# A change to a kernel

A Trainium2 kernel in raw Bass. Each change is traced through the code before it is run; then its result is given, and at the end why.

## The inputs

From the reference program:

~~~python
D_MODEL = 1024
BATCH = 1
SEQ = 256
DEPTH = 1
CTX_LEN = 256
GRID_W = 64
GDN_HEADS = 8
GDN_DK = 64
GDN_DV = 64
SSD_HEADS = 8
SSD_HEADDIM = 64
SSD_GROUPS = 2
SSD_STATE = 128
CONV_W = 5
CHUNK = 64
N_EXPERTS = 32
TOP_K = 4
D_EXPERT = 1024
SWIGLU_LIMIT = 7.0
SWIGLU_ALPHA = 1.702
MOE_BLOCK = 256
EPS = 1e-6
GDN_QK = GDN_HEADS * GDN_DK
GDN_V = GDN_HEADS * GDN_DV
GDN_CONV_CH = 2 * GDN_QK + GDN_V
GDN_COLS = GDN_CONV_CH + GDN_V + 4 * GDN_HEADS
SSD_INNER = SSD_HEADS * SSD_HEADDIM
SSD_BC = SSD_GROUPS * SSD_STATE
SSD_CONV_CH = SSD_INNER + 2 * SSD_BC
SSD_COLS = SSD_CONV_CH + SSD_INNER + 2 * SSD_HEADS
IN_COLS = GDN_COLS + SSD_COLS
D_MIX = GDN_V + SSD_INNER
kernel_name = "hybrid_gdn_ssd_moe_diffusion_layer"
~~~

The reference program's inputs, by name, type and shape:

~~~text
x: float32 [1, 256, 1024]
c: float32 [1, 1024]
ctx: float32 [1, 256, 1024]
c_ctx: float32 [1024]
w_ada: float32 [1, 1024, 6144]
b_ada: float32 [1, 6144]
norm_pre_mix: float32 [1, 1024]
norm_post_mix: float32 [1, 1024]
norm_pre_ffn: float32 [1, 1024]
norm_post_ffn: float32 [1, 1024]
w_in: float32 [1, 1024, 3632]
gdn_conv_w: float32 [1, 5, 1536]
gdn_A_log: float32 [1, 2, 8]
gdn_dt_bias: float32 [1, 2, 8]
gdn_norm_w: float32 [1, 64]
ssd_conv_w: float32 [1, 5, 1024]
ssd_conv_b: float32 [1, 1024]
ssd_A_log: float32 [1, 2, 8]
ssd_dt_bias: float32 [1, 2, 8]
ssd_D: float32 [1, 8]
ssd_norm_w: float32 [1, 512]
w_out: float32 [1, 1024, 1024]
w_router: float32 [1, 1024, 32]
b_router: float32 [1, 32]
w_gate: float32 [1, 32, 1024, 1024]
b_gate: float32 [1, 32, 1024]
w_up: float32 [1, 32, 1024, 1024]
b_up: float32 [1, 32, 1024]
w_down: float32 [1, 32, 1024, 1024]
b_down: float32 [1, 32, 1024]
~~~

## The kernel

This version passes the check below. Parts that the changes do not touch are left out, as marked.

~~~python
from contextlib import ExitStack
import concourse.bass as bass
from concourse import mybir
F32 = mybir.dt.float32
BF16 = mybir.dt.bfloat16
I32 = mybir.dt.int32
ALU = mybir.AluOpType
ACT = mybir.ActivationFunctionType
AX = mybir.AxisListType
P = 128
D = 1024
KT = D // P
CTX = SEQ = 256
ROWS, GRID_W = 4, 64
H = 8
C = 64
# ... lines 17 to 19 left out
SLOT = 64
MAX_MORE = SEQ * TOP_K // SLOT - 1
LIMIT, ALPHA = 7.0, 1.702
BIG = 1e30
# ... lines 24 to 33 stand in the diff
    for name, n in (("ident", 128), ("tri", 256), ("neg", 256), ("same", 128), ("row", 256),
                    ("qmask", 5 * 256), ("m1t", 256), ("pick", 2), ("first", 32), ("rowb", 128),
                    ("before", 128), ("ones", 128), ("slots", 128), ("iota32", 32),
                    ("eps", 1), ("lnq", 1), ("zero", 1), ("eye96", 32), ("k16", 16)):
# ... lines 38 to 41 left out
class Book:
    def __init__(self, old=None):
        self.old = old.new if old else {}
        self.per_old = old.per if old else {}
        self.new, self.per, self.dry = {}, {}, old is None
class Lane:
    def __init__(self, sems, book, name):
        self.sems, self.book, self.name = sems, book, name
        self.sem, self.n, self.turn, self.per = None, 0, None, 1
    def stage(self, name):
        self.sem_name = f"{self.name}_{name}"
        self.sem, self.n, self.turn = self.sems(self.sem_name), 0, None
    def mark(self, *step):
        self.n += 1
        if step:
            key = (self.name,) + step
            assert self.book.new.get(key, (self.sem_name,))[0] == self.sem_name, step
            self.book.new[key] = (self.sem_name, self.n)
        return self.sem, 1
    def own(self):
        return self.sem, self.n if self.turn is None else self.turn * self.per + self.n
    def at(self, who, *step, back=0):
        name, value = self.book.old.get((who,) + step) or self.book.new.get((who,) + step) or (f"{who}_dry", 1)
        assert self.book.dry or (who,) + step in self.book.old, (who, step)
        if name in self.book.per_old:
            value = (self.turn - back) * self.book.per_old[name] + value
        return self.sems(name), value
    def open_loop(self):
        self.per = self.book.per_old.get(self.sem_name, 1)
        return self.sem, self.per
    def begin_turn(self, turn):
        self.turn, self.n = turn, 0
    def end_turn(self):
        self.book.per[self.sem_name] = self.n
def view(ap, *dims):
    names = "abcdef"[:len(dims)]
    if len(dims) == 1:
        return ap
    return ap.rearrange(f"p ({' '.join(names)}) -> p {' '.join(names)}",
                        **{n: d for n, d in zip(names[:-1], dims[:-1])})
def lay_out_sbuf():
    at = {}
# ... lines 84 to 88 left out
        assert base <= ARENA, (base, items)
        return base
    keep = put(0, ("const", NCONST), ("x", 2 * D), ("rows", 4 * D), ("cols", 8 + 20 * 5 + 8),
               ("small", 720), ("gates", 2300))
# ... lines 93 to 99 stand in the diff
    s = put(ops, ("mix", 2 * D), ("sDT", 2 * 512), ("sMT", 16 * 128), ("xw", 8 * 512), ("SS", 2 * 4 * 512), ("SSt", 2 * 512),
            ("yt", 4 * 512), ("mixT", KT * 256), ("wout", KT * D))
    e = put(keep, ("h", 2 * D), ("hp", 3 * D), ("wr", 256), ("bias", 3 * 512), ("acc", 2 * D), ("hid", 6 * 512))
# ... lines 103 to 107 left out
def layer_program(nc, book, x, ctx, consts, cc, b_ada, w_ada, wfm, wz, wsm, cols, small, wrow, w_out, w_router,
                  w_gate, w_up, w_down, b_gate, b_up, b_down, out):
    stack = ExitStack()
    with stack:
        arena = stack.enter_context(nc.sbuf_tensor("arena", [P, ARENA], F32))
        intab = stack.enter_context(nc.sbuf_tensor("intab", [1, 16], I32))
        ps = [stack.enter_context(nc.psum_tensor(f"bank{i}", [P, 512], F32))[:, :] for i in range(8)]
# ... lines 115 to 119 left out
        def area(name, lo=0, n=None):
            base, size = AT[name]
            n = size - lo if n is None else n
            assert lo + n <= size, name
            return arena[:, base + lo:base + lo + n]
        def const(name, lo=0, n=None):
            base, size = CONSTS[name]
            return area("const", base + lo, size - lo if n is None else n)
# ... lines 128 to 133 left out
        rows = view(area("rows"), 4, D)
# ... lines 135 to 140 left out
        kT = view(area("kT"), 4, 512)
        qT = view(area("qT"), 4, 256)
        bT = view(area("bT"), 2, 512)
        cT = view(area("cT"), 2, 256)
        k_tm, v_tm, xs_tm = (view(area(n), 4, 512) for n in ("k_tm", "v_tm", "xs_tm"))
        b_tm = view(area("b_tm"), 4, 256)
        zs = view(area("z"), 4, 512)
        ctx_in = view(area("z"), 2, D)
        xmT = view(area("xmT"), KT, 768)
        modp, modq = area("modp"), area("modq")
        ada = view(area("ada"), 2, KT, 512)
# ... lines 152 to 158 stand in the diff
        g_at = [0]
        def gates(*dims):
            n = 1
# ... lines 162 to 168 left out
        ssq = gates(16)
# ... lines 170 to 172 left out
        tsp = gates(3, 4, 32)
# ... lines 174 to 192 left out
        SS = view(area("SS"), 4, 2, 512)
# ... lines 194 to 201 left out
        bias = area("bias").bitcast(BF16).rearrange("p (m d) -> p m d", m=3)
# ... lines 203 to 236 left out
        more_e = route(16)
        more_b = route(16)
        table = route(16)
# ... lines 240 to 245 stand in the diff
        def barrier(eng, me, name):
            for other in ("pe", "act", "dve", "pool", "sp"):
                if other != me.name:
# ... lines 249 to 252 left out
        def _(sp):
            L = lane("sp")
            ready = {}
            def load(name, dst, src):
                n = ready[name] = ready.get(name, 0) + 1
                sp.dma_start(dst, src).then_inc(sems(f"in_{name}"), 16)
# ... lines 259 to 265 left out
            def load_ada(use):
                load(f"ada{use % 2}", ada[:, use % 2], w_ada_v[:, :, use * 512:use * 512 + 512])
            def load_bada(use):
                if use:
                    sp.wait_ge(*L.at("pe", "ada", use - 1))
                load("bada", bada[0:1, :], b_ada[:, use * 512:use * 512 + 512])
# ... lines 272 to 276 left out
            load_bada(1)
            for i in range(2):
                load(f"win{i}", area("win", i * 1024, 1024), wfm[i])
            for use in (2, 3):
                sp.wait_ge(*L.at("pe", "slot", use - 2))
                load_ada(use)
                load_bada(use)
            for m in range(2):
                sp.wait_ge(*L.at("pe", "slot", 2 + m))
                load(f"ada{m}", ada[:, m], wz[m])
            load("wrow", area("rows", 0, 3 * D), wrow)
# ... lines 288 to 297 stand in the diff
                sp.nop().then_inc(*L.mark("end", st))
                barrier(sp, L, st)
            load("wout", wout, w_out.rearrange("(k p) n -> p k n", p=P))
            L.stage("ssd")
            sp.wait_ge(*L.own())
            sp.nop().then_inc(*L.mark("end", "ssd"))
            barrier(sp, L, "ssd")
            load("wr", area("wr"), w_router)
            for part in range(3):
                for m, b in enumerate((b_gate, b_up, b_down)):
                    load("bias", view(area("hid"), 3, D)[32 * part:32 * part + 32, m, :], b)
# ... lines 309 to 311 left out
            def pieces(turn, expert):
                L.begin_turn(turn)
                for n, (m, j) in enumerate(order):
                    sp.wait_ge(*L.at("pe", "piece", n, back=1))
                    src = halves[m][bass.ds(expert, 1), :, 2 * j:2 * j + 2, :].rearrange("e p k n -> p (e k) n")
                    sp.dma_start(ring[:, n], src).then_inc(sems(f"in_ring{n}"), 16)
# ... lines 318 to 320 left out
            sp.wait_ge(*L.at("dve", "table"))
            n_more = sp.value_load(intab[0:1, 15:16], min_val=0, max_val=MAX_MORE)
            with sp.Fori(0, MAX_MORE) as k:
                with sp.If(n_more > k):
                    expert = sp.value_load(intab[0:1, bass.ds(k, 1)], min_val=0, max_val=E_N - 1)
                    pieces(k + E_N + 1, expert)
            L.turn = None
            for t in range(2):
                sp.wait_ge(*L.at("dve", "out", t))
                sp.dma_start(out[t * P:t * P + P, :], hm[:, t]).then_inc(sems("stored"), 16)
            sp.wait_ge(sems("stored"), 32)
        @block.tensor
        def _(pe):
            L = lane("pe")
            mm = nc.tensor.matmul
            L.stage("proj")
# ... lines 337 to 343 stand in the diff
                    g = k % 4
                    last = mm(ps[bank][32 * g:32 * g + 32, :], sct[:, k, :], ada[:, use % 2, k, :],
                              start=(k < 4 and g > 0), stop=(k >= 4))
                last.then_inc(*L.mark("ada", use))
                book.new[("pe", "slot", use)] = book.new[("pe", "ada", use)]
            pe.wait_ge(*L.at("in", "const", 1))
            pe.wait_ge(*L.at("dve", "sct"))
            for use in range(4):
                ada_chunk(use, use % 2)
            pe.wait_ge(*L.at("act", "mod", 3))
# ... lines 354 to 357 left out
            for n, t in enumerate((2, 3, 0, 1)):
                pe.wait_ge(*L.at("dve", "xh", t))
# ... lines 360 to 367 left out
            pe.wait_ge(*L.at("in", "wsm", 1))
# ... lines 369 to 375 left out
            last.then_inc(*L.mark("sm"))
            for m in range(2):
                for t in range(2):
# ... lines 379 to 385 stand in the diff
                    last.then_inc(*L.mark("zt", m, t))
                book.new[("pe", "z", m)] = book.new[("pe", "zt", m, 1)]
            def cumulate():
# ... lines 389 to 394 left out
                last = mm(ps[6][:, 128:256], const("same"), gA.rearrange("p t c -> p (t c)"), start=True, stop=True)
                last.then_inc(*L.mark("cum"))
            def spread_last():
                pe.wait_ge(*L.at("act", "egl"))
                for half in range(2):
                    last = mm(ps[6][:, 256 + 128 * half:384 + 128 * half], const("row", 128 * half, 128),
                              egl.rearrange("p t c -> p (t c)"), start=True, stop=True)
                last.then_inc(*L.mark("eglb"))
            def fm(i):
                kind, j, both = FM[i]
                pe.wait_ge(*L.at("in", f"win{i % 2}", i // 2 + 1))
# ... lines 406 to 412 stand in the diff
                    else:
                        cols_ = xmT[:, k, 0:512] if both else xmT[:, k, 256:512]
                    dst = ps[i % 2][:, 0:512 if both else 256]
                    if both:
                        dst = view(dst, 2, 256)
                        if kind not in ("xs", "b"):
# ... lines 419 to 441 stand in the diff
            for i in range(NFM + 1):
                if i < NFM:
# ... lines 444 to 464 stand in the diff
            L.stage("delta")
            groups = [(t, hp) for t in range(NT) for hp in range(4)]
            def bank(g, which):
                return ps[4 * (g % 2) + which]
# ... lines 469 to 612 left out
            for n in range(7):
                pe.wait_ge(*L.at("pool", "xw"))
                for d in range(2):
                    t, half = divmod(n if d == 0 else 4 * (n // 4) + 3 - n % 4, 2)
                    r = slice(64 * half, 64 * half + 64)
                    bk = 2 + 2 * (n % 2) + d
# ... lines 619 to 745 left out
        def _(act):
            L = lane("act")
            f = nc.scalar.activation
            def xt_out(L, f, t, n):
# ... lines 750 to 753 left out
                for k in range(KT):
                    src = ps[4 + 2 * (n % 2) + k // 4][:, (k % 4) * 128:(k % 4) * 128 + 128]
                    f(xmT[:, k, base:base + 128], src, ACT.Identity, scale=a1[:, k, j:j + 1], bias=modc[:, k, j:j + 1]).then_inc(*L.mark("xmT", t))
            def rsqrt_of(L, f, step, t, src, tmp, dst):
                act.wait_ge(*L.at("dve", step, t))
                act.wait_ge(*L.own())
                f(tmp, src, ACT.Ln, scale=1.0 / D, bias=const("eps")).then_inc(*L.mark())
                act.wait_ge(*L.own())
                f(dst, tmp, ACT.Exp, scale=-0.5).then_inc(*L.mark("r1", t))
# ... lines 763 to 765 left out
            f(newt[:, 0, :], cin, ACT.Exp, scale=-1.0).then_inc(*L.mark("ec"))
            act.wait_ge(*L.at("in", "small", 1))
            f(nega, a_log, ACT.Exp).then_inc(*L.mark("eA"))
            for t in (2, 3, 0, 1):
                if t >= 2:
                    act.wait_ge(*L.at("in", "x", 1))
                    src = xin[:, t - 2]
                else:
                    act.wait_ge(*L.at("in", "ctx", 1))
                    src = ctx_in[:, t]
                act.wait_ge(*L.own())
                f(area("conv"), src, ACT.Square, accum_out=ssq[:, t:t + 1]).then_inc(*L.mark("ssq", t))
                act.wait_ge(*L.own())
                act.wait_ge(*L.at("in", "const", 1))
                f(ssq[:, 4 + t:5 + t], ssq[:, t:t + 1], ACT.Ln, scale=1.0 / D, bias=const("eps")).then_inc(*L.mark())
                act.wait_ge(*L.own())
                f(ssq[:, 8 + t:9 + t], ssq[:, 4 + t:5 + t], ACT.Exp, scale=-0.5).then_inc(*L.mark("rstd0", t))
                if t == 2:
                    for use in range(4):
                        act.wait_ge(*L.at("pe", "ada", use))
                        f(modp[:, 512 * use:512 * use + 512], ps[use % 2][:, :], ACT.Copy).then_inc(*L.mark("mod", use))
                if t != 2:
                    n = (3, 0, 1).index(t)
# ... lines 789 to 791 left out
            f(sm.rearrange("p a b -> p (a b)"), ps[3][:, 0:192], ACT.Copy).then_inc(*L.mark("sm"))
            act.wait_ge(*L.own())
            f(beta, sm[:, :, 0:16], ACT.Exp, scale=-1.0).then_inc(*L.mark("eb"))
# ... lines 795 to 828 stand in the diff
            for i in range(NFM + 1):
                if i < NFM:
                    kind, j, both = FM[i]
                    act.wait_ge(*L.at("pe", "fm", i))
# ... lines 833 to 854 stand in the diff
            L.stage("delta")
            groups = [(t, hp) for t in range(NT) for hp in range(4)]
            def bank(g, which):
                return ps[4 * (g % 2) + which]
            for g in range(0, 16, 2):
                pair = (g, g + 1)
                for h_ in pair:
                    act.wait_ge(*L.at("dve", "rel", h_))
                    f(DT[:, h_ % 2], DT[:, h_ % 2], ACT.Exp).then_inc(*L.mark("DT", h_))
                for h_ in pair:
                    act.wait_ge(*L.at("pe", "X2", h_))
                    act.wait_ge(*L.own())
                    f(X[:, h_ % 2], view(bank(h_, 1)[:, :], 4, 128), ACT.Copy).then_inc(*L.mark("X", h_, LEVELS[0]))
                for z in LEVELS:
                    for h_ in pair:
                        if z < LEVELS[-1]:
                            act.wait_ge(*L.at("pe", "XQ", h_, z))
                            act.wait_ge(*L.own())
                            f(X[:, h_ % 2], view(bank(h_, 1)[:, :], 4, 128), ACT.Copy).then_inc(*L.mark("X", h_, 2 * z))
                        act.wait_ge(*L.at("pe", "QX", h_, z))
                        act.wait_ge(*L.own())
                        f(XT[:, h_ % 2], view(bank(h_, 2)[:, :], 4, 128), ACT.Copy).then_inc(*L.mark("XT", h_, 2 * z))
                for h_ in pair:
                    t, hp = groups[h_]
                    act.wait_ge(*L.at("pe", "W", h_))
                    f(WT[:, t, hp], view(bank(h_, 1)[:, 0:256], 2, 128), ACT.Copy, scale=-1.0).then_inc(*L.mark("WT", h_))
            act.wait_ge(*L.own())
            for t in range(2):
                act.wait_ge(*L.at("dve", "Oss", t))
                f(ssq[:, 8 * t:8 * t + 8], ngrp[:, t, 0:8], ACT.Ln, scale=1.0 / C, bias=const("eps")).then_inc(*L.mark())
                act.wait_ge(*L.own())
                f(ngrp[:, t, 8:16], ssq[:, 8 * t:8 * t + 8], ACT.Exp, scale=-0.5).then_inc(*L.mark("Or", t))
# ... lines 887 to 891 left out
            for g in range(8):
                act.wait_ge(*L.at("dve", "srel", g))
                f(sDT[:, g % 2], sDT[:, g % 2], ACT.Exp).then_inc(*L.mark("sDT", g))
            for t in range(2):
                act.wait_ge(*L.at("dve", "Yss", t))
                act.wait_ge(*L.own())
                f(ssq[:, 4 * t:4 * t + 2], ngrp[:, t, 0:2], ACT.Ln, scale=1.0 / 256, bias=const("eps")).then_inc(*L.mark())
                act.wait_ge(*L.own())
                f(ngrp[:, t, 2:4], ssq[:, 4 * t:4 * t + 2], ACT.Exp, scale=-0.5).then_inc(*L.mark("Yr", t))
            for n, (m, t) in enumerate(((0, 0), (0, 1), (1, 0), (1, 1))):
                act.wait_ge(*L.at("pe", "mixT", m, t))
                src = view(ps[5 + n % 2][:, :], 4, 128)
                if m == 0:
                    f(mixT[:, 0:4, 128 * t:128 * t + 128], src, ACT.Copy).then_inc(*L.mark("mixT", m, t))
                else:
                    for k in range(4):
                        dst = mixT[:, 4 + k, :].rearrange("p (r w) -> p w r", r=ROWS)[:, 32 * t:32 * t + 32, :]
# ... lines 909 to 975 left out
        def _(dve):
# ... lines 977 to 992 left out
            v.memset(pad.rearrange("p a b c -> p (a b c)"), 0.0).then_inc(*L.mark("padz"))
# ... lines 994 to 996 left out
            v.reciprocal(newt[:, 0, :], newt[:, 0, :]).then_inc(*L.mark())
            dve.wait_ge(*L.own())
            dve.wait_ge(*L.at("in", "cc", 1))
            v.tensor_tensor(newt[:, 1, :], area("sc", 0, 16), newt[:, 0, :], ALU.mult).then_inc(*L.mark())
            dve.wait_ge(*L.own())
            v.memset(area("sc"), 0.0).then_inc(*L.mark())
# ... lines 1003 to 1006 left out
            for n, t in enumerate((2, 3, 0, 1)):
# ... lines 1008 to 1011 left out
                if t >= 2:
                    v.tensor_scalar(xh, xin[:, t - 2], r, None, ALU.mult).then_inc(*L.mark("xh", t))
                else:
                    dve.wait_ge(*L.at("in", "ctx", 1))
                    v.tensor_scalar(xh, ctx_in[:, t], r, None, ALU.mult).then_inc(*L.mark("xh", t))
# ... lines 1017 to 1027 left out
            v.reciprocal(beta, beta).then_inc(*L.mark())
            for t in range(NT):
                v.tensor_tensor(sp_[:, t], sm[:, t, 16:48], dt_b, ALU.add).then_inc(*L.mark())
            dve.wait_ge(*L.own())
            v.scalar_tensor_tensor(out=tsp[:, 0], in0=sp_, scalar=-1.0, in1=sp_, op0=ALU.mult, op1=ALU.max).then_inc(*L.mark("absy"))
# ... lines 1033 to 1039 stand in the diff
            dve.wait_ge(*L.own())
            v.tensor_tensor(tsp[:, 1], tsp[:, 1], gA, ALU.add).then_inc(*L.mark())
            dve.wait_ge(*L.own())
            v.reciprocal(tsp[:, 1], tsp[:, 1]).then_inc(*L.mark())
            dve.wait_ge(*L.own())
            v.tensor_tensor(tsp[:, 1], tsp[:, 1], tsp[:, 2], ALU.mult).then_inc(*L.mark())
            dve.wait_ge(*L.own())
            v.tensor_tensor(tsp[:, 1], tsp[:, 1], gA, ALU.add).then_inc(*L.mark())
            dve.wait_ge(*L.own())
            v.tensor_tensor(tsp[:, 1], tsp[:, 1], tsp[:, 0], ALU.mult).then_inc(*L.mark())
            dve.wait_ge(*L.own())
            v.scalar_tensor_tensor(out=sp_, in0=sp_, scalar=0.0, in1=tsp[:, 1], op0=ALU.max, op1=ALU.add).then_inc(*L.mark())
# ... lines 1052 to 1075 stand in the diff
                    if tap == 0:
                        if wi >= 12:
                            v.tensor_scalar(dst, src, convw[:, wi, 0:1], convb[:, wi - 12:wi - 11], ALU.mult, ALU.add).then_inc(*L.mark())
                        else:
                            v.tensor_scalar(dst, src, convw[:, wi, 0:1], None, ALU.mult).then_inc(*L.mark())
                    else:
# ... lines 1082 to 1094 stand in the diff
                        for t in range(NT):
                            v.tensor_copy(Gc[:, t].rearrange("p (k d h) -> p k d h", k=2, d=2)[:, :, d, :],
                                                view(ps[6][:, d * 64 + t * 16:d * 64 + t * 16 + 16], 2, 8)).then_inc(*L.mark())
# ... lines 1098 to 1123 stand in the diff
            L.stage("delta")
            groups = [(t, hp) for t in range(NT) for hp in range(4)]
            def bank(g, which):
                return ps[4 * (g % 2) + which]
            def decay(g):
# ... lines 1129 to 1132 left out
                for u in range(4):
                    par, d = divmod(u, 2)
# ... lines 1135 to 1207 left out
            for t in range(2):
# ... lines 1209 to 1211 left out
                for d in range(2):
                    for par in range(2):
                        e_ = eG[:, 2 + t, 8 * d + par:8 * d + 8:2].unsqueeze(2).broadcast_to([P, 4, C])
                        dst = (o_ if d == 0 else tmp).rearrange("p (a b c) -> p a b c", a=4, b=2)[:, :, par, :]
# ... lines 1216 to 1255 left out
            for n in range(7):
                for d in range(2):
                    dve.wait_ge(*L.at("pe", "BX", n, d))
                    dst = SS[:, n - 3, d] if n >= 3 else SSt[:, d]
# ... lines 1260 to 1295 left out
            for t in range(2):
# ... lines 1297 to 1301 left out
                for c_ in range(2):
                    s_ = slice(512 * c_, 512 * c_ + 512)
# ... lines 1304 to 1337 left out
            for t in range(2):
# ... lines 1339 to 1352 left out
                for k in range(TOP_K):
                    dst = (chosen[:, t], gate[:, t]) if k == 0 else (oneh[:, t], rtmp[:, t])
# ... lines 1355 to 1395 left out
            def block_of_rows(turn, expert, before=None):
# ... lines 1397 to 1411 left out
                v.tensor_scalar(selb[0:96, :], const("ones", 0, 64)[0:96, :], const("eye96")[0:96, bass.ds(expert, 1)], None, ALU.mult).then_inc(*L.mark("selb"))
# ... lines 1413 to 1423 left out
                v.reciprocal(hid[:, 4], hid[:, 4]).then_inc(*L.mark())
# ... lines 1425 to 1427 left out
                for t in range(2):
                    dve.wait_ge(*L.at("pe", "back", t))
                    dve.wait_ge(*L.own())
                    for c_ in range(2):
                        s_ = slice(512 * c_, 512 * c_ + 512)
                        v.tensor_tensor(acc[:, t, s_], acc[:, t, s_], ps[3 + c_][:, :], ALU.add).then_inc(*L.mark("acc", t))
# ... lines 1434 to 1446 left out
            for t in range(2):
                dve.wait_ge(*L.at("act", "r3", t))
                r = refine(newt[:, t, 10:11], newt[:, t, 8:9], newt[:, t, 11:13], 1.0 / D)
                v.scalar_tensor_tensor(out=acc[:, t], in0=acc[:, t], scalar=r, in1=rows[:, 2], op0=ALU.mult, op1=ALU.mult).then_inc(*L.mark())
# ... lines 1451 to 1453 left out
        def _(pool):
            L = lane("pool")
            g_ = nc.gpsimd
            L.stage("proj")
            pool.wait_ge(*L.at("act", "xmT", 3))
            for r in range(ROWS):
# ... lines 1460 to 1488 stand in the diff
            L.stage("delta")
            for half in range(2):
                r = slice(64 * half, 64 * half + 64)
                for t in range(NT):
                    for d in range(2):
                        n = step_of(2 * t + half, d)
                        pool.wait_ge(*L.own())
                        g_.tensor_copy(betaS[r, n], beta[r, t, 8 * d:8 * d + 8]).then_inc(*L.mark("betaS"))
            for par in range(2):
                r = slice(64 * par, 64 * par + 64)
                for c_ in range(8):
                    for d in range(2):
                        pool.wait_ge(*L.own())
                        g_.tensor_copy(eglS[r, step_of(c_, d), d], eglb[r, c_ % 2, c_ // 2, 8 * d + par:8 * d + 8:2]).then_inc(*L.mark("eglS"))
            def keg(g):
# ... lines 1504 to 1506 left out
                for d in range(2):
                    e_ = eG[:, t, 8 * d + 2 * hp:8 * d + 2 * hp + 2].unsqueeze(2).broadcast_to([P, 2, C])
                    pool.wait_ge(*L.own())
                    g_.tensor_tensor(keG[:, g % 2, d], view(k_tm[:, t, 128 * hp:128 * hp + 128], 2, C), e_, ALU.mult).then_inc(*L.mark("keG", g))
            def unit_diagonal(g):
# ... lines 1512 to 1519 left out
                for par in range(2):
                    pool.wait_ge(*L.own())
                    g_.tensor_tensor(XT[:, b, 2 * par:2 * par + 2], MT[:, b, 2 * par:2 * par + 2], m1t, ALU.mult).then_inc(*L.mark("X2T", g))
            parts = [(t, d, half) for t in range(NT) for d in range(2) for half in range(2)]
            for g in range(0, 16, 2):
# ... lines 1525 to 1528 left out
                for t, d, half in parts[g:g + 2]:
# ... lines 1530 to 1532 left out
                    g_.tensor_tensor(view(kdS[r, step_of(2 * t + half, d)], H, C), view(k_tm[r, t], H, C), e_, ALU.mult).then_inc(*L.mark("kdS"))
# ... lines 1534 to 1560 left out
            for n in range(1, 7):
                for d in range(2):
                    c_ = n if d == 0 else 4 * (n // 4) + 3 - n % 4
                    src = SS[:, n - 4, d] if n >= 4 else SSt[:, d]
                    dst = SS[:, n - 3, d] if n >= 3 else SSt[:, d]
# ... lines 1566 to 1581 left out
def kernel(**inputs):
# ... lines 1583 to 1596 left out
    wsm = k_tiles(np.concatenate([w_in[:, 2048:2080], w_in[:, 2080 + 1536:2080 + 1552]], axis=1))
# ... lines 1598 to 1603 left out
    wrow = np.concatenate([all_rows(a[n][0]) for n in ("norm_post_mix", "norm_pre_ffn", "norm_post_ffn")], axis=1)
# ... lines 1605 to 1612 left out
    book = None
    for _ in range(2):
# ... lines 1615 to 1617 left out
        book = Book(book)
        layer_program(nc, book, out=out, **aps)
    result = run_bass_kernel_spmd(nc, [{f"in_{k}": v for k, v in arrays.items()}], core_ids=[0])
    return result.results[0]["out_0"].reshape(1, SEQ, D)
def constants(np):
    p, q = np.arange(P)[:, None], np.arange(P)[None, :]
    same = (p // C == q // C)
# ... lines 1625 to 1651 left out
~~~

## The check

Each version is built for the chip and then run in the instruction-level simulator with its race detector on. The run must end, and the outputs must be finite and agree with the reference within bounds. A version can fail by a data race, a semaphore race, a deadlock, NaN or inf, wrong values, a read of memory that it has not written, or a refusal by the build. The simulator fills memory that was never written with NaN and refuses most reads of bytes that still belong to an earlier tile.

## Change 1, to the kernel above

~~~diff
--- before.py
+++ after.py
@@ -24,10 +24,13 @@
 ARENA = 53100
 LEVELS = (2, 4, 8, 16, 32)
 PIECES = 12
-FM = ([("k", i, True) for i in range(4)] + [("v", i, True) for i in range(4)]
-      + [("xs", i, True) for i in range(4)] + [("b", i, True) for i in range(2)]
-      + [("q", i, False) for i in range(4)] + [("c", i, False) for i in range(2)])
+FM = ([("k", i, True) for i in range(4)] + [("q", i, False) for i in range(4)]
+      + [("v", i, True) for i in range(4)] + [("xs", i, True) for i in range(4)]
+      + [("b", i, True) for i in range(2)] + [("c", i, False) for i in range(2)])
 NFM = len(FM)
+NKQ = 8
+TURNED = [i for i in range(NFM) if FM[i][0] in ("v", "xs", "b")] + [0, 1, 2, 3]
+ADA_AT = 11
 CONSTS = {}
 def _const_layout():
     at = 0
@@ -93,7 +96,7 @@
     ops = put(keep, ("kT", 4 * 512), ("qT", 4 * 256), ("bT", 2 * 512), ("cT", 2 * 256), ("k_tm", 4 * 512),
               ("v_tm", 4 * 512), ("xs_tm", 4 * 512), ("b_tm", 4 * 256), ("z", 4 * 512))
     put(ops, ("xmT", KT * 768), ("modp", 4 * 512), ("modq", 512), ("ada", 2 * 4096), ("win", 2 * 1024),
-        ("xh", D), ("pad", 2 * 520), ("conv", 2 * 512), ("sil", 2 * 512), ("bada", 512), ("sc", 256), ("wsm", 384))
+        ("xh", D), ("pad", 2 * 520), ("conv", 2 * 512), ("nrm", 6 * 512), ("bada", 512), ("sc", 256), ("wsm", 384))
     g = put(ops, ("DT", 2 * 512), ("MT", 2 * 512), ("X", 2 * 512), ("XT", 2 * 512), ("Q", 2 * 512), ("keG", 2 * 256),
             ("WT", 4096), ("attnT", 4096), ("kdS", 4096), ("US", 4096))
     g = put(g, ("S", 4 * 512), ("vS", 4 * 512), ("Sx", 512))
@@ -152,7 +155,8 @@
         win = view(area("win"), 2, KT, 128)
         xh = area("xh")
         pad = view(area("pad"), 2, 2, 260)
-        conv, sil = view(area("conv"), 2, 512), view(area("sil"), 2, 512)
+        conv = view(area("conv"), 2, 512)
+        nrm = area("nrm")
         bada = area("bada")
         sct = view(area("sc"), KT, 32)
         wsmt = view(area("wsm"), KT, 48)
@@ -240,6 +244,8 @@
         posc = route(2, 1)
         selb = route(32).bitcast(BF16)
         bstage = view(area("hid"), 6, 512)
+        def norm_of(i):
+            return nrm[:, 512 * i:512 * i + 512] if i < 4 else nrm[:, 2048 + 256 * (i - 4):2304 + 256 * (i - 4)]
         block = stack.enter_context(nc.Block())
         def lane(name):
             return Lane(sems, book, name)
@@ -288,10 +294,11 @@
             for i in range(2, NFM):
                 sp.wait_ge(*L.at("pe", "fm", i - 2))
                 load(f"win{i % 2}", area("win", (i % 2) * 1024, 1024), wfm[i])
-            for use in range(4, 12):
-                sp.wait_ge(*(L.at("pe", "z", use - 4) if use < 6 else L.at("pe", "slot", use - 2)))
-                load_ada(use)
-                load_bada(use)
+                use = i - ADA_AT + 5
+                if 4 <= use < 12:
+                    sp.wait_ge(*(L.at("pe", "z", use - 4) if use < 6 else L.at("pe", "slot", use - 2)))
+                    load_ada(use)
+                    load_bada(use)
             for st in ("proj", "delta"):
                 L.stage(st)
                 sp.wait_ge(*L.own())
@@ -337,7 +344,7 @@
             def ada_chunk(use, bank):
                 pe.wait_ge(*L.at("in", f"ada{use % 2}", use // 2 + 1 if use < 4 else use // 2 + 2))
                 pe.wait_ge(*L.at("in", "bada", use + 1))
-                if use >= 2:
+                if 2 <= use < 4:
                     pe.wait_ge(*L.at("act", "mod", use - 2))
                 mm(ps[bank][0:32, :], const("first")[0:1, :], bada[0:1, :], start=True, stop=False)
                 for k in range(KT):
@@ -379,7 +386,7 @@
                     if t == 0:
                         pe.wait_ge(*L.at("in", f"ada{m}", 3))
                     if m:
-                        pe.wait_ge(*L.at("dve", "z", t))
+                        pe.wait_ge(*L.at("act", "z", t))
                     base = 256 + 256 * m + 128 * t
                     for k in range(KT):
                         last = mm(ps[t], xmT[:, k, base:base + 128], ada[:, m, k, :], start=(k == 0), stop=(k == KT - 1))
@@ -406,7 +413,7 @@
                 if i >= 2:
                     pe.wait_ge(*L.at("act", "pad", i - 2))
                 elif i < 2:
-                    pe.wait_ge(*L.at("dve", "z", 2 + i))
+                    pe.wait_ge(*L.at("act", "z", 2 + i))
                 for k in range(KT):
                     if kind in ("xs", "b", "c"):
                         cols_ = xmT[:, k, 0:768].rearrange("p (a b) -> p a b", a=3)[:, 0:3:2, :] if both else xmT[:, k, 512:768]
@@ -419,23 +426,21 @@
                             cols_ = view(cols_, 2, 256)
                     last = mm(dst, win[:, i % 2, k, :], cols_, start=(k == 0), stop=(k == KT - 1))
                 last.then_inc(*L.mark("fm", i))
-            def norm(i):
-                kind, j, both = FM[i]
-                if kind not in "kq":
-                    return
-                pe.wait_ge(*L.at("pool", "sq", i))
-                w = 512 if both else 256
-                mm(ps[2][:, 0:w], const("same"), sil[:, i % 2, 0:w], start=True, stop=True).then_inc(*L.mark("ssq", i))
-            turned = [i for i in range(NFM) if FM[i][0] in ("k", "v", "xs", "b")]
+            def norms():
+                for i in range(NKQ):
+                    w = 512 if FM[i][2] else 256
+                    pe.wait_ge(*L.at("pool", "sq", i))
+                    if i >= 2:
+                        pe.wait_ge(*L.at("act", "ln", i - 2))
+                    bk = ps[2 if i % 2 == 0 else 7]
+                    mm(bk[:, 0:w], const("same"), norm_of(i), start=True, stop=True).then_inc(*L.mark("ssq", i))
             def turn(i):
                 kind, j, both = FM[i]
-                if i not in turned:
-                    return
-                n = turned.index(i)
-                pe.wait_ge(*L.at("pool", "out", i))
+                n = TURNED.index(i)
+                pe.wait_ge(*(L.at("pool", "kT", i) if kind == "k" else L.at("act", "silu", i)))
                 if n >= 2:
-                    pe.wait_ge(*L.at("act", "turned", turned[n - 2]))
-                src = {"k": kT[:, j], "b": bT[:, j] if kind == "b" else None}.get(kind, conv[:, i % 2])
+                    pe.wait_ge(*L.at("act", "turned", TURNED[n - 2]))
+                src = kT[:, j] if kind == "k" else bT[:, j] if kind == "b" else conv[:, i % 2]
                 for t in range(NT):
                     last = nc.tensor.transpose(ps[4 + n % 2][:, 128 * t:128 * t + 128], src[:, 128 * t:128 * t + 128], ident)
                 last.then_inc(*L.mark("turn", i))
@@ -444,21 +449,25 @@
                     fm(i)
                 if i == 1:
                     cumulate()
-                if i == 3:
+                if i == NKQ + 1:
+                    norms()
+                if i > NKQ and i - 1 in TURNED:
+                    turn(i - 1)
+                if NKQ + 3 <= i < NKQ + 7:
+                    turn(i - NKQ - 3)
+                if i == NKQ + 3:
                     spread_last()
-                if i >= 1:
-                    norm(i - 1)
-                    turn(i - 1)
-            for use in range(4, 12):
-                if use == 4:
-                    pe.wait_ge(*L.at("act", "pad", NFM - 2))
-                    pe.wait_ge(*L.at("act", "pad", NFM - 1))
-                    pe.wait_ge(*L.at("act", "rn", max(i for i in range(NFM) if FM[i][0] in "kq")))
-                ada_chunk(use, use % 2)
-                pe.wait_ge(*L.at("act", "mod", use))
-                if use >= 6:
-                    pe.wait_ge(*L.at("dve", "row", use - 2))
-                mm(ps[2 + use % 2], const("rowb"), modq, start=True, stop=True).then_inc(*L.mark("row", use))
+                if ADA_AT <= i < ADA_AT + 8:
+                    use = i - ADA_AT + 4
+                    if use > 4:
+                        pe.wait_ge(*L.at("act", "mod", use - 1))
+                    else:
+                        pe.wait_ge(*L.at("act", "ln", NKQ - 1))
+                    ada_chunk(use, 3)
+                    pe.wait_ge(*L.at("act", "mod", use))
+                    if use > 4:
+                        pe.wait_ge(*L.at("dve", "row", use - 1))
+                    mm(ps[7], const("rowb"), modq, start=True, stop=True).then_inc(*L.mark("row", use))
             pe.wait_ge(*L.own())
             pe.nop().then_inc(*L.mark("end", "proj"))
             barrier(pe, L, "proj")
@@ -795,34 +804,20 @@
             act.wait_ge(*L.at("dve", "absy"))
             f(tsp[:, 0], tsp[:, 0], ACT.Exp, scale=-1.0).then_inc(*L.mark("u"))
             act.wait_ge(*L.at("dve", "1+u"))
-            f(tsp[:, 2], tsp[:, 1], ACT.Ln).then_inc(*L.mark("ln"))
+            f(tsp[:, 2], tsp[:, 1], ACT.Ln).then_inc(*L.mark("lnw"))
             for m in range(2):
                 for t in range(2):
                     act.wait_ge(*L.at("pe", "zt", m, t))
-                    act.wait_ge(*L.own())
-                    f(zs[:, 2 * m + t], ps[t][:, :], ACT.Exp, scale=-1.0).then_inc(*L.mark("ez", m, t))
+                    f(zs[:, 2 * m + t], ps[t][:, :], ACT.Silu).then_inc(*L.mark("z", 2 * m + t))
             def silu_of(i):
                 kind, j, both = FM[i]
                 w = 512 if both else 256
                 act.wait_ge(*L.at("dve", "conv", i))
-                if i >= 2:
-                    act.wait_ge(*L.at("pool", "silu", i - 2))
-                f(sil[:, i % 2, 0:w], conv[:, i % 2, 0:w], ACT.Exp, scale=-1.0).then_inc(*L.mark("es", i))
-            def rnorm_of(i):
-                kind, j, both = FM[i]
-                if kind not in "kq":
-                    return
-                w = 512 if both else 256
-                act.wait_ge(*L.at("pe", "ssq", i))
-                f(sil[:, i % 2, 0:w], ps[2][:, 0:w], ACT.Ln, bias=const("eps")).then_inc(*L.mark())
-                act.wait_ge(*L.own())
-                f(sil[:, i % 2, 0:w], sil[:, i % 2, 0:w], ACT.Exp, scale=-0.5,
-                        bias=const("lnq") if kind == "q" else const("zero")).then_inc(*L.mark("rn", i))
+                dst = {"k": kT, "q": qT, "b": bT, "c": cT}[kind][:, j] if kind in "kqbc" else conv[:, i % 2, 0:w]
+                f(dst, conv[:, i % 2, 0:w], ACT.Silu).then_inc(*L.mark("silu", i))
             def turned_of(i):
                 kind, j, both = FM[i]
-                if kind not in ("k", "v", "xs", "b"):
-                    return
-                n = i
+                n = TURNED.index(i)
                 act.wait_ge(*L.at("pe", "turn", i))
                 dst = {"k": k_tm, "v": v_tm, "xs": xs_tm, "b": b_tm}[kind][:, :, 128 * j:128 * j + 128]
                 f(dst, view(ps[4 + n % 2][:, :], 4, 128), ACT.Copy).then_inc(*L.mark("turned", i))
@@ -833,22 +828,32 @@
                     act.wait_ge(*(L.at("dve", "padz") if i < 2 else L.at("dve", "conv", i - 2)))
                     w = 2 if both else 1
                     f(pad[:, i % 2, 0:w, 2:258], view(ps[i % 2][:, 0:256 * w], w, 256) if both
-                            else ps[i % 2][:, 0:256].rearrange("p (a b) -> p a b", a=1), ACT.Copy).then_inc(*L.mark("pad", i))
+                      else ps[i % 2][:, 0:256].rearrange("p (a b) -> p a b", a=1), ACT.Copy).then_inc(*L.mark("pad", i))
                     silu_of(i)
-                if i == 2:
+                if i == NKQ + 1:
+                    for m in range(NKQ):
+                        act.wait_ge(*L.at("pe", "ssq", m))
+                        bk = ps[2 if m % 2 == 0 else 7]
+                        f(norm_of(m), bk[:, 0:512 if FM[m][2] else 256], ACT.Ln, bias=const("eps")).then_inc(*L.mark("ln", m))
+                    act.wait_ge(*L.own())
+                    for m in range(NKQ):
+                        f(norm_of(m), norm_of(m), ACT.Exp, scale=-0.5,
+                          bias=const("lnq") if FM[m][0] == "q" else const("zero")).then_inc(*L.mark("rn", m))
                     act.wait_ge(*L.at("dve", "Gc"))
                     f(eG, Gc, ACT.Exp).then_inc(*L.mark("eG"))
                     f(egl, gl, ACT.Exp).then_inc(*L.mark("egl"))
                     act.wait_ge(*L.at("dve", "gl-G"))
                     f(ekd, ekd, ACT.Exp).then_inc(*L.mark("ekd"))
-                if i >= 1:
-                    rnorm_of(i - 1)
+                if i > NKQ and i - 1 in TURNED:
                     turned_of(i - 1)
-            for use in range(4, 12):
-                act.wait_ge(*L.at("pe", "ada", use))
-                if use > 4:
-                    act.wait_ge(*L.at("pe", "row", use - 1))
-                f(modq, ps[use % 2][:, :], ACT.Copy).then_inc(*L.mark("mod", use))
+                if NKQ + 3 <= i < NKQ + 7:
+                    turned_of(i - NKQ - 3)
+                if ADA_AT <= i < ADA_AT + 8:
+                    use = i - ADA_AT + 4
+                    act.wait_ge(*L.at("pe", "ada", use))
+                    if use > 4:
+                        act.wait_ge(*L.at("pe", "row", use - 1))
+                    f(modq, ps[3][:, :], ACT.Copy).then_inc(*L.mark("mod", use))
             act.wait_ge(*L.own())
             act.nop().then_inc(*L.mark("end", "proj"))
             barrier(act, L, "proj")
@@ -1033,7 +1038,7 @@
             dve.wait_ge(*L.at("act", "u"))
             v.tensor_scalar(tsp[:, 1], tsp[:, 0], 1.0, None, ALU.add).then_inc(*L.mark("1+u"))
             dve.wait_ge(*L.own())
-            dve.wait_ge(*L.at("act", "ln"))
+            dve.wait_ge(*L.at("act", "lnw"))
             v.tensor_scalar(tsp[:, 1], tsp[:, 1], -1.0, None, ALU.add).then_inc(*L.mark())
             dve.wait_ge(*L.own())
             v.tensor_scalar(gA, tsp[:, 1], 0.0, None, ALU.is_equal).then_inc(*L.mark())
@@ -1052,24 +1057,13 @@
             dve.wait_ge(*L.own())
             for t in range(NT):
                 v.tensor_tensor(gA[:, t], sp_[:, t], nega, ALU.mult).then_inc(*L.mark("gA"))
-            for m in range(2):
-                for t in range(2):
-                    dve.wait_ge(*L.at("act", "ez", m, t))
-                    z_ = zs[:, 2 * m + t]
-                    v.tensor_scalar(z_, z_, 1.0, None, ALU.add).then_inc(*L.mark())
-                    dve.wait_ge(*L.own())
-                    v.reciprocal(z_, z_).then_inc(*L.mark())
-                    dve.wait_ge(*L.own())
-                    v.tensor_tensor(z_, ps[t][:, :], z_, ALU.mult).then_inc(*L.mark("z", t + 2 * m))
             def conv_of(i):
                 kind, j, both = FM[i]
                 n, w = (512, 2) if both else (256, 1)
                 wi = {"q": 0, "k": 4, "v": 8, "xs": 12, "b": 16, "c": 18}[kind] + j
                 dve.wait_ge(*L.at("act", "pad", i))
                 if i >= 2:
-                    dve.wait_ge(*L.at("pool", "out", i - 2))
-                    if FM[i - 2][0] in ("v", "xs"):
-                        dve.wait_ge(*L.at("pe", "turn", i - 2))
+                    dve.wait_ge(*(L.at("pe", "turn", i - 2) if FM[i - 2][0] in ("v", "xs") else L.at("act", "silu", i - 2)))
                 dst = conv[:, i % 2, 0:n].rearrange("p (a b) -> p a b", a=w)
                 for tap in range(5):
                     src = pad[:, i % 2, 0:w, tap:tap + 256]
@@ -1082,13 +1076,26 @@
                         dve.wait_ge(*L.own())
                         v.scalar_tensor_tensor(out=dst, in0=src, scalar=convw[:, wi, tap:tap + 1], in1=dst,
                                                      op0=ALU.mult, op1=ALU.add).then_inc(*L.mark("conv", i))
-            def recip_of(i):
-                n = 512 if FM[i][2] else 256
-                dve.wait_ge(*L.at("pool", "1+e", i))
-                v.reciprocal(sil[:, i % 2, 0:n], sil[:, i % 2, 0:n]).then_inc(*L.mark("rs", i))
+            def row_out(use):
+                dve.wait_ge(*L.at("in", "wrow", 1))
+                dve.wait_ge(*L.at("pe", "row", use))
+                which, c_ = divmod(use - 4, 2)
+                r = slice(512 * c_, 512 * c_ + 512)
+                src = ps[7][:, :]
+                if which == 0:
+                    v.tensor_tensor(rows[:, 0, r], src, rows[:, 0, r], ALU.mult).then_inc(*L.mark("row", use))
+                elif which == 1:
+                    v.tensor_copy(rows[:, 3, r], src).then_inc(*L.mark("row", use))
+                elif which == 2:
+                    v.scalar_tensor_tensor(out=rows[:, 1, r], in0=src, scalar=1.0, in1=rows[:, 1, r],
+                                                 op0=ALU.add, op1=ALU.mult).then_inc(*L.mark("row", use))
+                else:
+                    v.tensor_tensor(rows[:, 2, r], src, rows[:, 2, r], ALU.mult).then_inc(*L.mark("row", use))
             for i in range(NFM + 1):
                 if i < NFM:
                     conv_of(i)
+                if ADA_AT <= i < ADA_AT + 8:
+                    row_out(i - ADA_AT + 4)
                 if i == 1:
                     dve.wait_ge(*L.at("pe", "cum"))
                     for d in range(2):
@@ -1098,26 +1105,9 @@
                     v.tensor_copy(gl, view(ps[6][:, 128:256], 4, 32)).then_inc(*L.mark("Gc"))
                     dve.wait_ge(*L.own())
                     v.tensor_tensor(ekd, gl, Gc, ALU.subtract).then_inc(*L.mark("gl-G"))
-                if i >= 1:
-                    recip_of(i - 1)
-                if i == 4:
+                if i == NKQ + 3:
                     dve.wait_ge(*L.at("pe", "eglb"))
                     v.tensor_copy(eglb.rearrange("p a b c -> p (a b c)"), ps[6][:, 256:512]).then_inc(*L.mark("eglb"))
-            dve.wait_ge(*L.at("in", "wrow", 1))
-            for use in range(4, 12):
-                dve.wait_ge(*L.at("pe", "row", use))
-                which, c_ = divmod(use - 4, 2)
-                r = slice(512 * c_, 512 * c_ + 512)
-                src = ps[2 + use % 2][:, :]
-                if which == 0:
-                    v.tensor_tensor(rows[:, 0, r], src, rows[:, 0, r], ALU.mult).then_inc(*L.mark("row", use))
-                elif which == 1:
-                    v.tensor_copy(rows[:, 3, r], src).then_inc(*L.mark("row", use))
-                elif which == 2:
-                    v.scalar_tensor_tensor(out=rows[:, 1, r], in0=src, scalar=1.0, in1=rows[:, 1, r],
-                                                 op0=ALU.add, op1=ALU.mult).then_inc(*L.mark("row", use))
-                else:
-                    v.tensor_tensor(rows[:, 2, r], src, rows[:, 2, r], ALU.mult).then_inc(*L.mark("row", use))
             dve.wait_ge(*L.own())
             dve.nop().then_inc(*L.mark("end", "proj"))
             barrier(dve, L, "proj")
@@ -1460,29 +1450,18 @@
                 dst = xmT[:, :, 512:768].rearrange("p k (w r) -> p k w r", r=ROWS)[:, :, :, r]
                 pool.wait_ge(*L.own())
                 g_.tensor_copy(dst, xmT[:, :, 256 + 64 * r:320 + 64 * r]).then_inc(*L.mark("perm"))
-            def silu(i):
+            for i in range(NKQ):
                 kind, j, both = FM[i]
-                w = 512 if both else 256
-                s_, c_ = sil[:, i % 2, 0:w], conv[:, i % 2, 0:w]
-                pool.wait_ge(*L.at("act", "es", i))
+                src = {"k": kT, "q": qT}[kind][:, j]
+                pool.wait_ge(*L.at("act", "silu", i))
                 pool.wait_ge(*L.own())
-                g_.tensor_scalar(s_, s_, 1.0, None, ALU.add).then_inc(*L.mark("1+e", i))
-                pool.wait_ge(*L.at("dve", "rs", i))
+                g_.tensor_tensor(norm_of(i), src, src, ALU.mult).then_inc(*L.mark("sq", i))
+            for i in range(NKQ):
+                kind, j, both = FM[i]
+                dst = {"k": kT, "q": qT}[kind][:, j]
+                pool.wait_ge(*L.at("act", "rn", i))
                 pool.wait_ge(*L.own())
-                dst = {"b": bT, "c": cT}[kind][:, j] if kind in "bc" else c_
-                pool.wait_ge(*L.own())
-                g_.tensor_tensor(dst, c_, s_, ALU.mult).then_inc(*L.mark("silu", i))
-                if kind in "kq":
-                    pool.wait_ge(*L.own())
-                    g_.tensor_tensor(s_, c_, c_, ALU.mult).then_inc(*L.mark("sq", i))
-                    pool.wait_ge(*L.at("act", "rn", i))
-                    pool.wait_ge(*L.own())
-                    g_.tensor_tensor({"k": kT, "q": qT}[kind][:, j], c_, s_, ALU.mult).then_inc(*L.mark("out", i))
-                    book.new[("pool", "silu", i)] = book.new[("pool", "out", i)]
-                else:
-                    book.new[("pool", "out", i)] = book.new[("pool", "silu", i)]
-            for i in range(NFM):
-                silu(i)
+                g_.tensor_tensor(dst, dst, norm_of(i), ALU.mult).then_inc(*L.mark("kT", i))
             pool.wait_ge(*L.own())
             pool.nop().then_inc(*L.mark("end", "proj"))
             barrier(pool, L, "proj")
~~~

### Trace

1. Hunks in order.
- `FM` becomes k 0-3, q 4-7, v 8-11, xs 12-15, b 16-17, c 18-19; `NKQ = 8`, `TURNED` and `ADA_AT = 11` are new.
- SBUF layout: `sil` (1024 columns) becomes `nrm` (3072), with view `norm_of`.
- SP: loads of `ada` and `bada` for uses 4-11 move into the `win` loop.
- PE `ada_chunk`: the `mod` wait is now limited to uses 2 and 3.
- PE: the `z` waits name ACT instead of DVE.
- PE: `norms()` is batched on banks 2 and 7; `turn` uses banks 4 and 5 in `TURNED` order; ada goes to bank 3 and the row broadcast to bank 7.
- ACT: `Silu` replaces the Exp chain; Ln and Exp are batched at i=9; `turned_of` and `modq` copies are interleaved.
- DVE: the z chain and `recip_of` go; `row_out` is interleaved; the `eglb` copy moves to i=11.
- Pool: a first loop of eight squares, then a loop of eight products marked `kT`.

2. Space. The constants add up to 3189 columns. `keep` is 3189+2048+4096+116+720+2300 = 12469. The nine `ops` buffers take 13824, so `ops` starts at 26293. The projection set is 6144+2048+512+8192+2048+1024+1040+1024+3072+512+256+384 = 26256. The end is 52549 columns, or 210196 bytes, against `ARENA = 53100`, or 212400 bytes. It fits, as far as the printed items go. `norm_of(7)` is columns 2816 to 3072, inside `nrm`.

3. SP stream. `use = i - 6`, so i=10 to 17 give uses 4 to 11. At i=10 the wait is on PE `z` 0, then `load_bada(4)` waits for `ada` 3; both are before the FM loop on PE. At i=11, `win` 11 is loaded first, then `load_bada(5)` waits for PE `ada` 4, issued at PE i=11 after `fm(11)`. At i=17, `win` 17 precedes the wait for `ada` 10, issued at PE i=17. The load counts still match `use // 2 + 2`: ada0 holds uses 0, 2, wz0, then use 4 as the fourth. SP adds no cycle of its own.

4. The z path. ACT writes `zs[:, 2m+t]` from `ps[t]` after `zt`, marking `z` 2m+t. For m=1, PE waits on `L.at("act", "z", t)`; `fm(0)` and `fm(1)` wait on `z` 2 and 3. The last reader of `ps[t]` is now ACT, so these waits cover it. ACT reading PSUM and writing fp32 SBUF is legal.

5. The first trips, i=0 to 8. PE issues `fm(i)` into `ps[i % 2]` and for i>=2 waits for `pad` i-2. ACT `pad` i waits for `conv` i-2. DVE `conv_of(i)` waits for ACT `silu` i-2 on the k and q items, which is the last reader of that conv slot. Is the squares' source safe? `silu` writes `kT` or `qT`, and Pool reads it after `L.at("act", "silu", i)`. The product that rewrites `kT[j]` comes after all squares and after its own `rn`, with `pool.wait_ge(*L.own())` between. Closed.

6. i=9. PE issues `fm(9)`, then `norms()`. For m=0 and 1 it needs only `sq`; for m=2 it needs ACT `ln` 0. ACT reaches Ln after `silu_of(9)`, which needs `fm` 9 and `conv` 9; `conv` 9 waits for `silu` 7. All are available. Through m=7 PE and ACT alternate on banks 2 and 7. The Exp pass has an own wait ahead of it. PE then does `turn(8)`: n=0, bank 4, waiting for `silu` 8. ACT does `turned_of(8)`. At i=10 the pair is `turn(9)` and `turned_of(9)`, n=1, bank 5. Both trips complete.

7. i=11 on PE, in order: `fm(11)`; `turn(10)`, since `i - 1 in TURNED`; then `turn(i - NKQ - 3)`, which is `turn(0)`. `turn(10)` has n=2 and waits for `turned` of `TURNED[0]`, item 8, done at ACT i=9. What does `turn(0)` wait for? `TURNED` lists ten items 8 to 17 and then 0, 1, 2, 3, so `TURNED.index(0)` is 10. Its first wait, `L.at("pool", "kT", 0)`, is met after `rn` 0. Its second is `L.at("act", "turned", TURNED[n - 2])`, with `TURNED[8]` = 16.

8. Who marks `turned` 16? Only `turned_of(16)`, called on ACT as `turned_of(i - 1)` at i=17. It waits on `L.at("pe", "turn", 16)`. PE issues `turn(16)` at its own i=17, six trips after `turn(0)` on the same queue. ACT also needs `fm` 12 and later items before it gets there, and PE has not issued those.

9. Can another increment satisfy the wait? `at` takes the recorded step and count from `book.old`; for `turned` 16 that is the count at ACT i=17 on the cumulative projection semaphore. ACT stalls earlier: at i=11 it does `pad` 11, `silu` 11 and `turned_of(10)`, then waits in `turned_of(0)` for PE `turn` 0. Its count stays below the required value. PE waits for ACT and ACT for PE, whatever the timing. DVE stops in `row_out(4)` on PE `row` 4, and SP in `load_bada(5)` on PE `ada` 4.

10. The list order would be right if items 0 to 3 were turned after 17, but the calls place them at i=11 to 14. With n=10 the bank is 4, just used by n=2, so the predecessor in the list is also not the predecessor in time. That hazard lies behind the stuck wait and is not met.

11. Remaining places. Bank 3 for ada: use 4 waits for `ln` 7, after ACT's `sm` copy; later uses wait for `mod` use-1. Bank 7 for rows: the `ln` 7 wait covers its norm reader, and later uses wait for DVE `row` use-1. `modq` is rewritten only after PE `row` use-1. These are ordered. The host packing of `wfm` in FM order is left out; it could affect values only. Whether left-out lines still name removed steps such as `dve z` cannot be seen.

12. Weighing. Nothing before PE i=11 shows a race or an illegal operand. The wait in `turn(0)` on a copy that depends on a later `turn(16)` is a cycle on every schedule, so the forecast is that the run stops there, in the projection stage, with PE and ACT waiting on each other.

Verdict before the run: it deadlocks (chance of passing: 2 in 100).

### Result

The version deadlocked.

~~~text
DeadlockException: Deadlock detected!
simulate(): machine quiescent with 25 timeline(s) still parked — deadlock:
  Core 0: PE waits for ACT, ACT waits for PE.
  The program has branches, so an instruction said to be still to come may never run.
  Core 0: PE is stuck at I-
~~~

## Trying a fix

Steps 7 to 9 found this fault: "PE waits for ACT, ACT waits for PE" is `turn(0)` against `turned_of(0)`; the message is cut at "I-". A repair must list `TURNED` in call order, which mends waits and banks on both engines, for items 1 to 3 too.

~~~diff
--- before.py
+++ after.py
@@ -30,5 +30,5 @@
 NFM = len(FM)
 NKQ = 8
-TURNED = [i for i in range(NFM) if FM[i][0] in ("v", "xs", "b")] + [0, 1, 2, 3]
+TURNED = [8, 9, 10, 0, 11, 1, 12, 2, 13, 3, 14, 15, 16, 17]
 ADA_AT = 11
 CONSTS = {}
~~~

`turn(0)` now has n=3, bank 5, and waits for `turned` 9, done at i=10. Every later turn waits for a copy already issued or due without it, and bank parity follows call order. The fourteen members are unchanged. The risk is what the deadlock hid: the interleaved ada, row and `eglb` steps have not run through, and the left-out packing of `wfm` could still give wrong values. The printed waits there close, so a pass is likely. Chance of passing: 85 in 100.

The patched version passed the check.

The pass confirms that call order in `TURNED` lets the projection stage finish and that the interleaved steps and left-out lines give accepted values; the patched version was not run on a chip. The patch cures the fault in the one list that both engines read, drops no wait and gives up no part of the change. The "must" before the run was too strong, and the banks needed no mending: with the old list, calling items 0 to 3 after item 17 on both engines would also make each wait name an earlier copy. The batched norms, `Silu` and the moved ada chunks were tested only together, so none is proven alone.

## Why change 1 failed

A wait for the copy two entries back can be met only if the turn that this copy reads does not stand behind the wait in PE's queue. `turn(16)` stands behind `turn(0)`. A list in call order is enough to exclude this. Before the change, `turn(i - 1)` walked its list in ascending order, so each such copy belonged to an earlier trip and to the same bank.

A chip would be expected to hang too (not run). The code makes the wait unsatisfiable, and the Trainium skill's page on debugging hangs names unsatisfiable semaphore waits as a cause.

The trace in hindsight. Both forecasts were right. Steps 7 and 8 decided the first one, and they hold. Step 10 is right that n=2 and n=10 share bank 4 in adjacent turns, but wrong to call that a hazard behind the stuck wait. ACT marks `turned` 10 before `turned` 16 on the same cumulative semaphore, so a wait that reached the count of `turned` 16 would also cover the copy of item 10. In the patched version `turn(10)` takes bank 4 and `turn(0)` bank 5. Step 11 left open the packing of `wfm` and any left-out use of removed steps; the patched version, which differs only in `TURNED`, settles both for the simulator. Step 2's sum covered printed items only.

To carry over. When a list supplies both the bank parity and the "two before" wait, as `TURNED` does here, write out the calls in loop order and compare them with the list; an entry called earlier than its list position can wait for work queued behind it.
